# A change to a kernel

A Trainium2 kernel in raw Bass. Each change is traced through the code before it is run; then its result is given, and at the end why.

## The inputs

From the reference program:

~~~python
D_MODEL = 1024
BATCH = 1
SEQ = 256
DEPTH = 1
CHUNK = 64
N_META = 16
META_PAD = CHUNK - N_META
D_MIX = D_MODEL
GLA_HEADS = 4
GLA_VAL = D_MIX // 2
GLA_DV = GLA_VAL // GLA_HEADS
GLA_KEY = GLA_VAL // 2
GLA_DK = GLA_KEY // GLA_HEADS
GLA_GATE_RANK = 16
GLA_TAU = 16.0
SSD_INNER = D_MIX - GLA_VAL
SSD_HEADDIM = 64
SSD_HEADS = SSD_INNER // SSD_HEADDIM
SSD_GROUPS = 2
SSD_HEADS_PER_GROUP = SSD_HEADS // SSD_GROUPS
SSD_STATE = 128
SSD_CONV = 4
SSD_CONV_CH = SSD_INNER + 2 * SSD_GROUPS * SSD_STATE
IN_SPLITS = (GLA_KEY, GLA_KEY, GLA_VAL, GLA_VAL, GLA_GATE_RANK, SSD_INNER, SSD_CONV_CH, SSD_HEADS)
D_IN_PROJ = sum(IN_SPLITS)
N_EXPERTS = 32
TOP_K = 4
D_FF = D_MODEL
SWIGLU_LIMIT = 7.0
SWIGLU_ALPHA = 1.702
MOE_BLOCK = 256
DEEPNORM_ALPHA = (2.0 * DEPTH) ** 0.25
DEEPNORM_BETA = (8.0 * DEPTH) ** -0.25
LN_EPS = 1e-5
RMS_EPS = 1e-6
kernel_name = "hymba_gla_ssd_deepnorm_moe"
~~~

The reference program's inputs, by name, type and shape:

~~~text
x: float32 [1, 256, 1024]
meta_tokens: float32 [16, 1024]
ln_in_g: float32 [1024]
ln_in_b: float32 [1024]
w_in: float32 [1, 1024, 3096]
gla_w_a2: float32 [1, 16, 256]
gla_b_a: float32 [1, 256]
gla_norm_g: float32 [1, 512]
ssd_conv_w: float32 [1, 4, 1024]
ssd_conv_b: float32 [1, 1024]
ssd_dt_bias: float32 [1, 8]
ssd_a_log: float32 [1, 8]
ssd_d: float32 [1, 8]
ssd_norm_g: float32 [1, 512]
w_out: float32 [1, 1024, 1024]
ln1_g: float32 [1, 1024]
ln1_b: float32 [1, 1024]
router_w: float32 [1, 1024, 32]
router_b: float32 [1, 32]
moe_w_gate: float32 [1, 32, 1024, 1024]
moe_w_up: float32 [1, 32, 1024, 1024]
moe_b_gate: float32 [1, 32, 1024]
moe_b_up: float32 [1, 32, 1024]
moe_w_down: float32 [1, 32, 1024, 1024]
moe_b_down: float32 [1, 32, 1024]
ln2_g: float32 [1, 1024]
ln2_b: float32 [1, 1024]
~~~

## The kernel

This version passes the check below. Parts that the changes do not touch are left out, as marked.

~~~python
import concourse.bass as bass
from concourse import mybir
from contextlib import ExitStack
F32 = mybir.dt.float32
BF16 = mybir.dt.bfloat16
I32 = mybir.dt.int32
U32 = mybir.dt.uint32
ALU = mybir.AluOpType
ACT = mybir.ActivationFunctionType
AX_X = mybir.AxisListType.X
P = 128
D = 1024
KT = D // P
SEQ = 256
NT = SEQ // P
META = 16
TOK = META + SEQ
CHUNK = 64
NCH = SEQ // CHUNK
GKEY, GVAL, GH, GDK, GDV, GRANK = 256, 512, 4, 64, 128, 16
TAU = 16.0
SIN, SHD, SHEADS, SGRP, SST, NCONV = 512, 64, 8, 2, 128, 4
XBC = SIN + 2 * SGRP * SST
XC = XBC // P
NE, FF = 32, 1024
LIMIT, SALPHA = 7.0, 1.702
DN_ALPHA = 2.0 ** 0.25
LN_EPS, RMS_EPS = 1e-5, 1e-6
C_Q, C_K, C_V, C_OG, C_A1, C_Z = 0, 256, 512, 1024, 1536, 1552
C_XBC, C_DT = C_Z + SIN, C_Z + SIN + XBC
MH = (slice(0, META), slice(64, 64 + META))
MH1 = 64 + META
SR = 64 + GRANK + SHEADS
HK, HV = GKEY // 2, GVAL // 2
RING = 16
UW = 2048
UPE = 3 * D * FF // (P * UW)
UNROLL = 4
ROUNDS = NE // UNROLL
SPARE = 3
S_AT = (UNROLL - 1) * UPE
SL = 64
NJ = SEQ // SL
MAXX = NT * P * 4 // SL
W_ORDER = [C_XBC + 256 * i for i in range(4)] + [C_K, C_V, C_V + 256, C_Q, C_Z, C_Z + 256, C_OG, C_OG + 256]
U_XBC, U_K, U_V, U_Q, U_Z, U_OG, U_OUT = 0, 4, 5, 7, 8, 10, 12
def build(nc, x, meta, ln_in_g, ln_in_b, w_in, gla_w_a2, gla_b_a, gla_norm_g, ssd_conv_w, ssd_conv_b,
          ssd_dt_bias, ssd_a_log, ssd_d, ssd_norm_g, w_out, ln1_g, ln1_b, router_w, router_b,
          w_gate, w_up, b_gate, b_up, w_down, b_down, ln2_g, ln2_b, out):
    with ExitStack() as ctx:
        def sb(name, shape, dt=F32):
            return ctx.enter_context(nc.sbuf_tensor(name, shape, dt))
        def sem(name):
            return ctx.enter_context(nc.semaphore(name))
        ring = sb("ring", [P, RING, UW])
        arena = sb("arena", [P, 19392])
        bank = [ctx.enter_context(nc.psum_tensor(f"bank{i}", [P, 512], F32)) for i in range(8)]
        def cut(at, *shape, parts=P, dt=F32):
            n = 1
            for s in shape:
                n *= s
            words = n if dt in (F32, I32, U32) else n // 2
            v = arena[0:parts, at:at + words]
            if dt is not F32:
                v = v.bitcast(dt)
            if len(shape) == 2:
                v = v.rearrange("p (a b) -> p a b", a=shape[0])
            if len(shape) == 3:
                v = v.rearrange("p (a b c) -> p a b c", a=shape[0], b=shape[1])
            return v
        xh = cut(0, NT, D)
        metah = cut(2048, D, parts=META)
        k_m = cut(2048, GKEY // 2, parts=MH1)
        v_m = cut(2176, GVAL // 2, parts=MH1)
        la_m = cut(2432, GKEY // 2, parts=MH1)
        hT = cut(3072, KT, TOK)
        mixT = cut(3072, KT, SEQ)
        h1T = cut(3072, KT, SEQ)
        lnbc = cut(5248, 2, D)
        normg = cut(7296, D)
        v_t = cut(8320, NT, GVAL)
        og = cut(8320, NT, GVAL)
        k_t = cut(9344, NT, GKEY)
        tmp = cut(9856, NT, GKEY)
        z_t = cut(9344, NT, SIN)
        o_n = cut(10368, NT, GVAL)
        la = cut(10368, NT, GKEY)
        expD = cut(10880, GKEY // 2, parts=MH1)
        qT = cut(11136, 2, SEQ)
        cacc = cut(11648, 2, TOK)
        csig = cut(12192, 2, TOK)
        CT = cut(12736, SGRP, SEQ)
        xs = cut(13248, 3, SIN)
        y1 = cut(14784, NT, SIN)
        Bt = cut(15808, 3, SGRP * SST)
        Sg = cut(16576, NCH + 1, 2, GDV)
        prow = cut(16576, P, parts=72)
        w_a2e = cut(16704, GKEY, parts=SR)
        w_small = cut(16960, KT, 24)
        Ss = cut(17856, 3, SIN)
        sT = cut(17856, TOK, parts=SR)
        b_dn = cut(11648, D, parts=NE)
        rw = cut(12672, KT, NE)
        rb = cut(12928, NE)
        eid = cut(13100, NE)
        bparts = cut(13248, 2, FF, parts=96, dt=BF16)
        braw = cut(16576, 2, FF, parts=96)
        spare = [cut(at, 2, D) for at in (8320, 16576, 5248)]
        xT = cut(3072, 2, KT, SL)
        a_c = cut(4096, 512)
        s_c = cut(4608, 512)
        u_c = cut(11136, 512)
        hidT = cut(10368, 4, P)
        y_s = cut(14784, 512)
        GT = cut(15296, SEQ, parts=NE)
        selG = cut(7296, 2, NT, P)
        sel = cut(7808, 2, NT, SL)
        selGT = cut(15808, SEQ)
        oh = cut(16064, 2, SL, parts=96, dt=BF16)
        iota = cut(18624, NJ, P)
        tri_s = cut(12960, P)
        z2 = cut(11648, NT, D)
        logit = cut(2048, NT, NE)
        top8 = cut(2112, NT, 8)
        idx8 = cut(2128, NT, 8, dt=U32)
        idxf = cut(2144, NT, 4)
        onehot = cut(2160, NT, 4, NE)
        ghot = cut(2416, NT, 4, NE)
        mask = cut(2672, NT, NE)
        gate = cut(2736, NT, NE)
        posm = cut(2802, NT, NE)
        gate4 = cut(2868, NT, 8)
        flag = cut(8064, 3, NE, parts=1)
        rank = cut(8160, 3 * NE, parts=1)
        xcount = cut(8256, 1, parts=1, dt=I32)
        xlist2 = cut(8260, 2, MAXX, parts=1, dt=I32)
        xlist = xlist2[:, 0, :]
        flag_e = cut(9344, 3, NE, parts=1)
        flag_j = cut(9440, 3, NE, parts=1)
        xlf = cut(9536, 2, MAXX, parts=1)
        xscr = cut(9568, 3 * NE, parts=1)
        small = sb("small", [P, 336])
        o = [0]
        def sm(*shape):
            n = 1
            for s in shape:
                n *= s
            v = small[:, o[0]:o[0] + n]
            o[0] += n
            if len(shape) == 2:
                v = v.rearrange("p (a b) -> p a b", a=shape[0])
            return v
        stats = sm(2, 6)
        mv = sm(3, 2)
# ... lines 155 to 180 left out
        landed = [sem(f"landed{s}") for s in range(RING)]
        spare_in = sem("spare_in")
        unit_used = sem("unit_used")
        half_used = sem("half_used")
# ... lines 185 to 194 left out
        z_ps, z_sig, z_ok, og_ps, og_sig = sem("z_ps"), sem("z_sig"), sem("z_ok"), sem("og_ps"), sem("og_sig")
        y_mid, ssq, rms_in, rms, mix_y, o_ok, mix_o = sem("y_mid"), sem("ssq"), sem("rms_in"), sem("rms"), sem("mix_y"), sem("o_ok"), sem("mix_o")
        mixT_ps, mixT_act, mixT_dve, wout_ps = sem("mixT_ps"), sem("mixT_act"), sem("mixT_dve"), sem("wout_ps")
        var1, rstd1, h1_hat, h1_ok, h1T_ps, h1T_act, h1T_dve, logit_ps = (sem("var1"), sem("rstd1"), sem("h1_hat"), sem("h1_ok"), sem("h1T_ps"),
                                                                          sem("h1T_act"), sem("h1T_dve"), sem("logit_ps"))
        top_ok, gexp, mask_ok, pos_ps, GT_ps, GT_ok = sem("top_ok"), sem("gexp"), sem("mask_ok"), sem("pos_ps"), sem("GT_ps"), sem("GT_ok")
        iota_ok, residual_ok, bparts_ok, list_ok = sem("iota_ok"), sem("residual_ok"), sem("bparts_ok"), sem("list_ok")
        sel_ok, selG_ok, gath_ps, xT_ok, selT_ps, selGT_ok = sem("sel_ok"), sem("selG_ok"), sem("gath_ps"), sem("xT_ok"), sem("selT_ps"), sem("selGT_ok")
        g_ps, u_ps, a_ok, sig_ok, u_ok, as_ok, hid_ok = sem("g_ps"), sem("u_ps"), sem("a_ok"), sem("sig_ok"), sem("u_ok"), sem("as_ok"), sem("hid_ok")
        hidT_ps, hidT_ok, d_ps, yd_ok = sem("hidT_ps"), sem("hidT_ok"), sem("d_ps"), sem("yd_ok")
        scat = [sem(f"scat{t}") for t in range(NT)]
        var2, rstd2, fin = sem("var2"), sem("rstd2"), sem("fin")
        def linker(eng, s):
            n = [0]
            def link(ins):
                n[0] += 1
                ins.then_inc(s, 1)
                eng.wait_ge(s, n[0])
            return link
        def unit_src(e, u):
            m = (w_gate, w_up, w_down)[u // (UPE // 3)]
            q = u % (UPE // 3)
            return m[0, e].rearrange("(k p) n -> p k n", p=P)[:, 2 * q:2 * q + 2, :] if isinstance(e, int) else \
                m[0, bass.ds(e, 1)].rearrange("a (k p) n -> p (a k) n", p=P)[:, 2 * q:2 * q + 2, :]
        def slot(s):
            return ring[:, s, :].rearrange("p (k n) -> p k n", k=2)
        def ring_at(it, i):
            if isinstance(it, int) and it == ROUNDS - 1 and i >= S_AT:
                return None if i < S_AT + SPARE else i - SPARE
            return i
        block = ctx.enter_context(nc.Block())
        @block.sync
        def _(sp):
            for t in range(NT):
                sp.dma_start(xh[:, t, :], x[0, t * P:(t + 1) * P, :]).then_inc(x_in[t], 16)
            sp.dma_start(prow[0:8, :], ln_in_g.rearrange("(c p) -> c p", p=P)).then_inc(params_in, 16)
            sp.dma_start(prow[8:16, :], ln_in_b.rearrange("(c p) -> c p", p=P)).then_inc(params_in, 16)
            sp.dma_start(prow[16:48, :], ssd_conv_w[0].rearrange("j (c p) -> (j c) p", p=P)).then_inc(params_in, 16)
            sp.dma_start(prow[48:56, :], ssd_conv_b[0].rearrange("(c p) -> c p", p=P)).then_inc(params_in, 16)
            sp.dma_start(prow[56:64, :], ln1_g[0].rearrange("(c p) -> c p", p=P)).then_inc(params_in, 16)
            sp.dma_start(prow[64:72, :], ln1_b[0].rearrange("(c p) -> c p", p=P)).then_inc(params_in, 16)
            for n, c0 in enumerate(W_ORDER):
                sp.dma_start(ring[:, n, :].rearrange("p (k n) -> p k n", k=KT),
                             w_in[0, :, c0:c0 + 256].rearrange("(k p) n -> p k n", p=P)).then_inc(landed[n], 16)
                if n == 3:
                    sp.dma_start(w_small[:, :, 0:GRANK], w_in[0, :, C_A1:C_A1 + GRANK].rearrange("(k p) n -> p k n", p=P)).then_inc(small_in, 16)
                    sp.dma_start(w_small[:, :, GRANK:24], w_in[0, :, C_DT:C_DT + SHEADS].rearrange("(k p) n -> p k n", p=P)).then_inc(small_in, 16)
                    sp.wait_ge(zeroed, 1)
                    sp.dma_start(w_a2e[0:GRANK, :], gla_w_a2[0]).then_inc(small_in, 16)
                    sp.dma_start(w_a2e[64:64 + GRANK, :], gla_w_a2[0]).then_inc(small_in, 16)
                    sp.dma_start(w_a2e[24:25, :], gla_b_a).then_inc(small_in, 16)
                    sp.dma_start(dtb, ssd_dt_bias.broadcast_to([P, SHEADS])).then_inc(small_in, 16)
                    sp.dma_start(alog, ssd_a_log.broadcast_to([P, SHEADS])).then_inc(small_in, 16)
                    sp.dma_start(dskip, ssd_d.broadcast_to([P, SHEADS])).then_inc(small_in, 16)
            sp.dma_start(lnbc[:, 0, :], ln_in_g.rearrange("(a n) -> a n", a=1).broadcast_to([P, D])).then_inc(lnin_in, 16)
            sp.dma_start(lnbc[:, 1, :], ln_in_b.rearrange("(a n) -> a n", a=1).broadcast_to([P, D])).then_inc(lnin_in, 16)
            sp.dma_start(normg[:, 0:GVAL], gla_norm_g.broadcast_to([P, GVAL])).then_inc(normg_in, 16)
            sp.dma_start(normg[:, GVAL:D], ssd_norm_g.broadcast_to([P, SIN])).then_inc(normg_in, 16)
            for n in range(4):
                sp.dma_start(ring[:, U_OUT + n, :].rearrange("p (k n) -> p k n", k=KT),
                             w_out[0, :, 256 * n:256 * n + 256].rearrange("(k p) n -> p k n", p=P)).then_inc(landed[U_OUT + n], 16)
            w_used = [(conv_ps, 2), (conv_ps, 4), (conv_ps, 6), (conv_ps, 8), (k_ps, 1), (v_ps, 3), (v_ps, 3), (q_ps, 1),
                      (half_used, 1), (z_ps, 2), (half_used, 2), (og_ps, 2), (wout_ps, 3), (wout_ps, 3), (wout_ps, 4), (wout_ps, 4)]
            def load_spare(q):
                sp.dma_start(spare[q], unit_src(NE - 1, q)).then_inc(spare_in, 16)
            def experts(it):
                first = isinstance(it, int) and it == 0
                for i in range(UPE * UNROLL):
                    at = ring_at(it, i)
                    if at is None:
                        continue
                    before = at - RING
                    if first and i == U_OUT:
                        sp.wait_ge(mixT_ps, 4)
                        load_spare(0)
                        sp.wait_ge(bparts_ok, 1)
                        load_spare(1)
                    if first and before < 0:
                        sp.wait_ge(*w_used[i])
                    else:
                        k, u = before // UPE, before % UPE
                        m, q = u // 4, u % 4
                        if q == 3:
                            sp.wait_ge((g_ps, u_ps, d_ps)[m], it * UNROLL + (k + 1))
                        else:
                            sp.wait_ge(unit_used, (it * UNROLL + k) * 9 + (3 * m + q + 1))
                    sp.dma_start(slot(at % RING), unit_src(it * UNROLL + i // UPE, i % UPE)).then_inc(landed[at % RING], 16)
                    if first and i == RING - 1:
                        sp.wait_ge(h1_ok, NT)
                        load_spare(2)
            experts(0)
            with sp.Fori(1, ROUNDS - 1) as it:
                experts(it)
            experts(ROUNDS - 1)
            sp.wait_ge(g_ps, NE)
            sp.dma_start(lnbc[:, 0, :], ln2_g.broadcast_to([P, D])).then_inc(ln2_in, 16)
            sp.dma_start(lnbc[:, 1, :], ln2_b.broadcast_to([P, D])).then_inc(ln2_in, 16)
            sp.wait_ge(list_ok, 1)
            nx = sp.value_load(xcount[0:1, 0:1], min_val=0, max_val=MAXX)
            with sp.If(nx > 0):
                sp.wait_ge(list_ok, 2)
                with sp.Fori(0, nx) as i:
                    sp.wait_ge(d_ps, i + NE)
                    e = sp.value_load(xlist[0:1, bass.ds(i, 1)], min_val=0, max_val=NE - 1)
                    for u in range(UPE):
                        sp.dma_start(slot(u), unit_src(e, u)).then_inc(landed[u], 16)
            for t in range(NT):
                sp.wait_ge(fin, 2 * t + 1)
                sp.dma_start(out[0, t * P:(t + 1) * P, 0:512], z2[:, t, 0:512]).then_inc(out_done, 16)
        @block.gpsimd
        def _(pool):
            link = linker(pool, pool_step)
            link(nc.gpsimd.memset(ident[:, :], 0.0))
            nc.gpsimd.affine_select(out=ident[:, :], in_=ident[:, :], compare_op=ALU.not_equal, fill=1.0,
                                    base=0, pattern=[[-1, P]], channel_multiplier=1).then_inc(consts, 1)
            nc.gpsimd.memset(ones[:, :], 1.0).then_inc(consts, 1)
            link(nc.gpsimd.memset(tri[:, :], 1.0 / TAU))
            link(nc.gpsimd.affine_select(out=tri[:, :], in_=tri[:, :], compare_op=ALU.is_gt, fill=0.0,
                                         base=0, pattern=[[-1, P]], channel_multiplier=1))
            nc.gpsimd.memset(tri[CHUNK:P, 0:CHUNK], 0.0).then_inc(consts, 1)
            for c in range(XC):
                pool.wait_ge(csig_ok, c + 1)
                if c < 6:
                    dst, at = cacc[:, c % 2, :], slice(0, TOK)
                else:
                    dst, at = CT[:, c - 6, :], slice(META, TOK)
                nc.gpsimd.tensor_tensor(dst, cacc[:, c % 2, at], csig[:, c % 2, at], ALU.mult).then_inc(silu, 1)
# ... lines 322 to 335 left out
            pool.wait_ge(o_ps, 2)
            nc.gpsimd.iota(iota[:, :, :].rearrange("p j (h s) -> p j h s", h=2), [[SL, NJ], [0, 2], [1, SL]], base=0,
                           channel_multiplier=0, allow_small_or_imprecise_dtypes=True).then_inc(iota_ok, 1)
            link(nc.gpsimd.memset(eid, 0.0))
            for q in range(3):
                v = eid[NE * q:NE * (q + 1), 0:NE]
                link(nc.gpsimd.affine_select(out=v, in_=v, compare_op=ALU.not_equal, fill=1.0, base=0, pattern=[[-1, NE]],
                                             channel_multiplier=1))
# ... lines 344 to 356 left out
        def _(act):
            link = linker(act, act_step)
            act.dma_start(metah[:, :], meta).then_inc(meta_in, 16)
            def inv_sqrt(src, dst, wait_for, n, done):
                act.wait_ge(wait_for, n)
                link(nc.scalar.activation(dst, src, ACT.Ln))
                nc.scalar.activation(dst, dst, ACT.Exp, scale=-0.5).then_inc(done, 1)
            def mixT_evac(b, kt):
                nc.scalar.activation(mixT[:, kt:kt + 2, :].rearrange("p a n -> p (a n)"), b[:, :], ACT.Copy).then_inc(mixT_act, 1)
            inv_sqrt(vtmp, rstd, var_in, 1, rstd_in)
            act.wait_ge(pcol_ok, 1)
# ... lines 368 to 371 left out
            def c_evac(c):
                act.wait_ge(cT_ps, c + 1)
                b = bank[7] if c % 2 == 0 else bank[3]
                dst, at = (xs, c * P) if c < 4 else (Bt, (c - 4) * P)
                nc.scalar.activation(dst[:, 0:NT, at:at + P], b[:, 0:2 * P].rearrange("p (t n) -> p t n", t=NT), ACT.Copy)
                nc.scalar.activation(dst[0:META, 2, at:at + P], b[0:META, 2 * P:3 * P], ACT.Copy).then_inc(cT_ok, 1)
            for c in range(XC):
                act.wait_ge(conv, c + 1)
# ... lines 380 to 384 left out
            act.wait_ge(sT_ps, 1)
            nc.scalar.activation(sT[0:24, :], bank[0][0:24, 0:TOK], ACT.Copy)
            nc.scalar.activation(sT[64:SR, :], bank[0][64:SR, 0:TOK], ACT.Copy).then_inc(sT_ok, 1)
            act.wait_ge(dtx_ok, 1)
            act.wait_ge(small_in, 128)
# ... lines 390 to 418 left out
            for t in range(NT):
                act.wait_ge(v_ps, t + 1)
                nc.scalar.activation(v_t[:, t, :], bank[(5, 7)[t]][:, :], ACT.Copy).then_inc(v_ok, 1)
            act.wait_ge(v_ps, 3)
            for m in MH:
                ins = nc.scalar.activation(v_m[m, :], bank[3][m, 0:HV], ACT.Copy)
            ins.then_inc(v_ok, 1)
            act.wait_ge(q_ps, 1)
            nc.scalar.activation(qT[:, :, :].rearrange("p a n -> p (a n)"), bank[5][:, :], ACT.Copy, scale=GDK ** -0.5).then_inc(q_ok, 1)
            for t in range(NT):
                act.wait_ge(z_ps, t + 1)
# ... lines 430 to 462 left out
            def og_sigmoid(t):
                act.wait_ge(og_ps, t + 1)
                nc.scalar.activation(og[:, t, :], bank[(6, 7)[t]][:, :], ACT.Sigmoid).then_inc(og_sig, 1)
            og_sigmoid(0)
            og_sigmoid(1)
            act.wait_ge(mixT_ps, 1)
            mixT_evac(bank[0], 4)
            act.wait_ge(mixT_ps, 2)
            mixT_evac(bank[5], 6)
            act.wait_ge(mixT_ps, 3)
            mixT_evac(bank[6], 0)
            for t in range(NT):
                inv_sqrt(vtmp[:, t:t + 1], rstd[:, t:t + 1], var1, t + 1, rstd1)
                act.wait_ge(h1T_ps, 2 * t + 1)
                for kt in range(4):
                    nc.scalar.activation(h1T[:, kt, t * P:(t + 1) * P], bank[(0, 6)[t]][:, kt * P:(kt + 1) * P], ACT.Identity,
                                         bias=pcol[:, 64 + kt:65 + kt], scale=pcol[:, 56 + kt:57 + kt]).then_inc(h1T_act, 1)
            act.wait_ge(top_ok, 1)
            for t in range(NT):
                ins = nc.scalar.activation(gate4[:, t, 0:4], top8[:, t, 0:4], ACT.Exp, bias=gmax[:, t:t + 1])
            ins.then_inc(gexp, 1)
            act.wait_ge(GT_ps, 1)
            nc.scalar.activation(GT, bank[6][0:NE, 0:SEQ], ACT.Copy).then_inc(GT_ok, 1)
            def xT_evac(n, par, done):
                act.wait_ge(gath_ps, n + 1)
                if done is not None:
                    act.wait_ge(u_ps, done)
                nc.scalar.activation(xT[:, par, :, :].rearrange("p k s -> p (k s)"), bank[7][:, :], ACT.Copy).then_inc(xT_ok, 1)
            def tile(n, par, first, ahead):
                act.wait_ge(a_ok, n + 1)
                nc.scalar.activation(s_c, a_c, ACT.Sigmoid, scale=SALPHA).then_inc(sig_ok, 1)
                if ahead:
                    xT_evac(n + 1, 1 - par, None if first else n)
                act.wait_ge(selT_ps, n + 1)
                nc.scalar.activation(selGT, bank[6][:, 0:SEQ], ACT.Copy).then_inc(selGT_ok, 1)
                act.wait_ge(hidT_ps, n + 1)
                if not first:
                    act.wait_ge(d_ps, n)
                nc.scalar.activation(hidT[:, :, :].rearrange("p c n -> p (c n)"), bank[7][:, :], ACT.Copy).then_inc(hidT_ok, 1)
            xT_evac(0, 0, None)
            for k in range(UNROLL):
                tile(k, k % 2, k == 0, True)
            with act.Fori(1, ROUNDS - 1) as it:
                for k in range(UNROLL):
                    tile(it * UNROLL + k, k % 2, False, True)
            for k in range(UNROLL):
                tile(NE - UNROLL + k, k % 2, False, k < UNROLL - 1)
            act.wait_ge(list_ok, 1)
            nx = act.value_load(xcount[0:1, 0:1], min_val=0, max_val=MAXX)
            with act.If(nx > 0):
                with act.Fori(0, nx) as i:
                    xT_evac(i + NE, 0, i + NE)
                    tile(i + NE, 0, False, False)
            inv_sqrt(vtmp[:, 0:NT], rstd[:, 0:NT], var2, 1, rstd2)
            for t in range(NT):
# ... lines 518 to 521 left out
        def _(pe):
# ... lines 523 to 525 left out
            def keep_clock(b, n):
                for _ in range(n):
                    tr(b[:, 0:P], ident[:, :], ident[:, :])
            def wslot(n, kt, a=0, b=256):
                return ring[:, n, :].rearrange("p (k n) -> p k n", k=KT)[:, kt, a:b]
            pe.wait_ge(consts, 3)
            pe.wait_ge(params_in, 96)
# ... lines 533 to 535 left out
            for kt in range(KT):
                if kt >= 4:
                    pe.wait_ge(hT_act if kt % 2 == 0 else hT_dve, kt // 2 - 1)
                b = bank[kt % 4]
                tr(b[:, 0:META], metah[:, kt * P:(kt + 1) * P], ident[0:META, 0:META])
# ... lines 541 to 546 left out
            def c_transposes(c):
                b = bank[7] if c % 2 == 0 else bank[3]
                pe.wait_ge(silu, c + 1)
                if c == 0:
                    pe.wait_ge(pcol_ok, 1)
                if c >= 2:
                    pe.wait_ge(cT_ok, c - 1)
                src = cacc[:, c % 2, :]
                for t in range(NT):
                    tr(b[:, t * P:(t + 1) * P], src[:, META + t * P:META + (t + 1) * P], ident[:, :])
                tr(b[0:META, 2 * P:3 * P], src[:, 0:META], ident[:, :]).then_inc(cT_ps, 1)
# ... lines 558 to 573 left out
            def token_major(outs, n):
                for t in range(NT):
                    for kt in range(KT):
                        ins = mm(outs[t], hT[:, kt, META + t * P:META + (t + 1) * P], wslot(n, kt), start=kt == 0, stop=kt == KT - 1)
                return ins
            def meta_rows(dst, cols, slots):
                for kt in range(KT):
                    for m, (n, a) in zip(MH, slots):
                        ins = mm(dst[m, :], hT[:, kt, 0:META], wslot(n, kt, a, a + cols), start=kt == 0, stop=kt == KT - 1)
                return ins
            pe.wait_ge(landed[U_K], 16)
            pe.wait_ge(conv, 7)
# ... lines 586 to 633 left out
            def ssd_update(c):
                b = bank[ssd_banks[c]]
                for g in range(SGRP):
                    if c == 0:
                        k, w = Bt[0:META, 2, g * SST:(g + 1) * SST], xs[0:META, 2, g * 256:(g + 1) * 256]
                    else:
                        r = CHUNK * ((c - 1) % 2)
                        k, w = Bt[r:r + CHUNK, (c - 1) // 2, g * SST:(g + 1) * SST], xs[r:r + CHUNK, (c - 1) // 2, g * 256:(g + 1) * 256]
                    ins = mm(b[:, g * 256:(g + 1) * 256], k, w, start=True, stop=True)
                ins.then_inc(us_ps, 1)
# ... lines 644 to 648 left out
            for i in range(2):
                for kt in range(KT):
                    ins = mm(bank[5][:, i * SEQ:(i + 1) * SEQ], wslot(U_Q, kt, i * P, (i + 1) * P), hT[:, kt, META:TOK],
                             start=kt == 0, stop=kt == KT - 1)
            ins.then_inc(q_ps, 1)
            pe.wait_ge(v_ok, 3)
            def gla_update(c):
                b, at = (bank[7], 0) if c == 0 else (bank[3] if c % 2 else bank[2], ((c - 1) // 2) * 256)
                for h in range(GH):
                    if c == 0 and h == 2:
                        link(ins)
                    dst = b[64 * (h % 2):64 * (h % 2) + 64, at + (h // 2) * GDV:at + (h // 2 + 1) * GDV]
                    if c == 0:
                        m, i = MH[h // 2], h % 2
                        kk, vv = k_m[m, i * GDK:(i + 1) * GDK], v_m[m, i * GDV:(i + 1) * GDV]
                    else:
                        r = CHUNK * ((c - 1) % 2)
                        kk, vv = k_t[r:r + CHUNK, (c - 1) // 2, h * GDK:(h + 1) * GDK], v_t[r:r + CHUNK, (c - 1) // 2, h * GDV:(h + 1) * GDV]
                    ins = mm(dst, kk, vv, start=True, stop=True)
                return ins
            gla_update(0).then_inc(ug_ps, 1)
            for c in (1, 3):
# ... lines 671 to 690 left out
            def ssd_out(c):
                pe.wait_ge(Ss_ok, c + 1)
                r = CHUNK * ((c - 1) % 2)
                b = bank[(4, 1)[(c - 1) // 2]]
                for g in range(SGRP):
                    ins = mm(b[r:r + CHUNK, g * 256:(g + 1) * 256], CT[:, g, (c - 1) * CHUNK:c * CHUNK], Ss[:, c % 3, g * 256:(g + 1) * 256],
                             start=True, stop=True)
                ins.then_inc(y_ps, 1)
            pe.wait_ge(silu, XC)
            pe.wait_ge(Ss_ok, 3)
            def gla_out(hb):
                for c in range(1, NCH + 1):
                    r = CHUNK * ((c - 1) % 2)
                    t = (c - 1) // 2
                    for i in range(2):
                        q = qT[64 * hb:64 * hb + 64, i, (c - 1) * CHUNK:c * CHUNK]
                        ins = mm(bank[3 - hb][r:r + CHUNK, t * 256 + i * GDV:t * 256 + (i + 1) * GDV], q,
                                 Sg[64 * hb:64 * hb + 64, c, i, :], start=True, stop=True)
                ins.then_inc(o_ps, 1)
# ... lines 710 to 715 left out
            def mix_transposes(b, src, kts):
                for j, kt in enumerate(kts):
                    for t in range(NT):
                        at = (kt % 4) * P
                        ins = tr(b[:, j * SEQ + t * P:j * SEQ + (t + 1) * P], src[:, t, at:at + P], ident[:, :])
                ins.then_inc(mixT_ps, 1)
            for hf in range(2):
# ... lines 723 to 735 left out
            def out_part(t, kts, first):
                for nb in range(2):
                    b = bank[((1, 4), (2, 3))[t][nb]]
                    for kt in kts:
                        ins = mm(b[:, :], mixT[:, kt, t * P:(t + 1) * P],
                                 ring[:, U_OUT + 2 * nb:U_OUT + 2 * nb + 2, kt * 256:(kt + 1) * 256],
                                 start=first and kt == kts[0], stop=(not first) and kt == kts[-1], skip_group_check=True)
                    if not first:
                        ins.then_inc(wout_ps, 1)
# ... lines 745 to 756 left out
            for t in range(NT):
# ... lines 758 to 771 left out
                if t == 0:
                    keep_clock(bank[1], 18)
            ins.then_inc(logit_ps, 1)
            keep_clock(bank[1], 18)
            pe.wait_ge(mask_ok, 1)
# ... lines 777 to 787 left out
            def start_sums():
                pe.wait_ge(GT_ok, 1)
                for t in range(NT):
                    for h in range(2):
                        mm(bank[2 * t + h][:, :], GT[:, t * P:(t + 1) * P], b_dn[:, h * 512:(h + 1) * 512], start=True, stop=False,
                           skip_group_check=True)
            def add_residual():
                pe.wait_ge(residual_ok, 1)
                for t in range(NT):
                    for h in range(2):
                        mm(bank[2 * t + h][:, :], residual[:, :], xh[:, t, h * 512:(h + 1) * 512], start=False, stop=False,
                           skip_group_check=True)
            def gather(n, par):
                pe.wait_ge(sel_ok, n + 1)
                for kt in range(KT):
                    for t in range(NT):
                        ins = mm(bank[7][:, kt * SL:(kt + 1) * SL], xh[:, t, kt * P:(kt + 1) * P], sel[:, par, t, :], start=t == 0, stop=t == 1)
                ins.then_inc(gath_ps, 1)
            def scatter(n, t):
                pe.wait_ge(yd_ok, n + 1)
                for h in range(2):
                    ins = mm(bank[2 * t + h][:, :], selGT[h * SL:(h + 1) * SL, t * P:(t + 1) * P], y_s[h * SL:(h + 1) * SL, :],
                             start=False, stop=False, skip_group_check=True)
                ins.then_inc(scat[t], 1)
            def tile(n, par, first, unit_at, arrived, gathers, scatters):
                def hidden(m, b, free, done):
                    if not first:
                        pe.wait_ge(free, n)
                    for h in range(2):
                        mm(b[h * SL:(h + 1) * SL, :], oh[:, par, :], bparts[:, m, h * 512:(h + 1) * 512], start=True, stop=False)
                    for q in range(4):
                        arrived(4 * m + q)
                        for k in range(2):
                            kt = 2 * q + k
                            for h in range(2):
                                ins = mm(b[h * SL:(h + 1) * SL, :], xT[:, par, kt, :], unit_at(4 * m + q)[:, k, h * 512:(h + 1) * 512],
                                         start=False, stop=kt == KT - 1)
                        ins.then_inc(done if q == 3 else unit_used, 1)
                pe.wait_ge(selG_ok, n + 1)
                pe.wait_ge(xT_ok, n + 1)
                hidden(0, bank[4], a_ok, g_ps)
                if gathers:
                    gather(n + 1, 1 - par)
                if scatters:
                    scatter(n - 1, 0)
                hidden(1, bank[5], u_ok, u_ps)
                if scatters:
                    scatter(n - 1, 1)
                if first:
                    start_sums()
                for t in range(NT):
                    ins = tr(bank[6][:, t * P:(t + 1) * P], selG[:, par, t, :], ident[:, :])
                ins.then_inc(selT_ps, 1)
                if gathers:
                    pe.wait_ge(xT_ok, n + 2)
                pe.wait_ge(hid_ok, n + 1)
                for c in range(4):
                    ins = tr(bank[7][:, c * P:(c + 1) * P], u_c[:, c * P:(c + 1) * P], ident[:, :])
                ins.then_inc(hidT_ps, 1)
                pe.wait_ge(selGT_ok, n + 1)
                pe.wait_ge(hidT_ok, n + 1)
                for q in range(4):
                    arrived(8 + q)
                    for k in range(2):
                        kt = 2 * q + k
                        for h in range(2):
                            ins = mm(bank[6][h * SL:(h + 1) * SL, :], hidT[:, kt % 4, (kt // 4) * SL:(kt // 4 + 1) * SL],
                                     unit_at(8 + q)[:, k, h * 512:(h + 1) * 512], start=kt == 0, stop=kt == KT - 1)
                    ins.then_inc(d_ps if q == 3 else unit_used, 1)
            def experts(it):
                for k in range(UNROLL):
                    def unit_at(u):
                        at = ring_at(it, UPE * k + u)
                        return spare[u] if at is None else slot(at % RING)
                    def arrived(u):
                        at = ring_at(it, UPE * k + u)
                        if at is None:
                            pe.wait_ge(spare_in, 16 * SPARE)
                        else:
                            pe.wait_ge(landed[at % RING], it * (UPE * UNROLL // RING * 16) + (2 + at // RING) * 16)
                    n = it * UNROLL + k
                    first, last = (isinstance(n, int) and n == m for m in (0, NE - 1))
                    tile(n, k % 2, first, unit_at, arrived, not last, not first)
            pe.wait_ge(h1_ok, NT)
            gather(0, 0)
            pe.wait_ge(bparts_ok, 1)
            experts(0)
            with pe.Fori(1, ROUNDS - 1) as it:
                experts(it)
            add_residual()
            experts(ROUNDS - 1)
            for t in range(NT):
                scatter(NE - 1, t)
            pe.wait_ge(list_ok, 1)
            nx = pe.value_load(xcount[0:1, 0:1], min_val=0, max_val=MAXX)
            with pe.If(nx > 0):
                with pe.Fori(0, nx) as i:
                    gather(i + NE, 0)
                    def arrived(u):
                        uses = 1 + (NE * UPE - SPARE + RING - 1 - u) // RING
                        pe.wait_ge(landed[u], i * 16 + (uses + 1) * 16)
                    tile(i + NE, 0, False, slot, arrived, False, False)
# ... lines 890 to 892 left out
        def _(dve):
# ... lines 894 to 904 left out
            def refine(y, v, t):
                link(tt(t, y, y, ALU.mult))
                link(tt(t, t, v, ALU.mult))
                link(ts(t, t, -0.5, 1.5, ALU.mult, ALU.add))
                link(tt(y, y, t, ALU.mult))
            def moments(src, n, t):
                for i in range(2):
                    last = nc.vector.bn_stats(stats[0:n, i, :], src[:, i * 512:(i + 1) * 512])
                link(last)
                link(nc.vector.bn_aggr(mv[0:n, t, :], stats[0:n, :, :]))
# ... lines 915 to 918 left out
            moments(metah[:, :], META, 2)
            ts(vtmp, mv[:, :, 1], LN_EPS, None, ALU.add).then_inc(var_in, 1)
            dve.wait_ge(pcol_ps, 1)
            copy(pcol, bank[7][:, 0:72]).then_inc(pcol_ok, 1)
# ... lines 923 to 949 left out
            dve.wait_ge(dt_e, 1)
            link(ts(dt_c, dt_a, 1.0, None, ALU.add))
            link(ts(dt_w, dt_c, -1.0, None, ALU.add))
            link(tt(dt_w, dt_a, dt_w, ALU.subtract))
            link(nc.vector.reciprocal(dt_c, dt_c))
# ... lines 955 to 978 left out
            def ssd_scan(c):
                dve.wait_ge(us_ps, c + 1)
                if c == 0:
                    copy(Ss[:, 0, :], bank[1][:, :]).then_inc(Ss_ok, 1)
                    return
                dve.wait_ge(Ss_ok, c)
                if c == NCH:
                    dve.wait_ge(y_ps, 1)
                new = Ss[:, c % 3, :]
                link(tt(new.rearrange("p (h q) -> p h q", h=SHEADS), Ss[:, (c - 1) % 3, :].rearrange("p (h q) -> p h q", h=SHEADS),
                        decs[:, c - 1, :].unsqueeze(2).broadcast_to([P, SHEADS, SHD]), ALU.mult))
                tt(new, new, bank[ssd_banks[c]][:, :], ALU.add).then_inc(Ss_ok, 1)
# ... lines 991 to 994 left out
            for c in range(1, NCH + 1):
                dve.wait_ge(ug_ps, 2 if c % 2 else 3)
                dve.wait_ge(Sg_ok, c)
                b, at = bank[3] if c % 2 else bank[2], ((c - 1) // 2) * 256
                for i in range(2):
                    ins = stt(Sg[:, c, i, :], Sg[:, c - 1, i, :], decg[:, i * 4 + c - 1:i * 4 + c], b[:, at + i * GDV:at + (i + 1) * GDV],
# ... lines 1001 to 1045 left out
            def h1T_evac(t):
                dve.wait_ge(h1T_ps, 2 * t + 2)
                for j in range(4):
                    kt = 4 + j
                    ts(h1T[:, kt, t * P:(t + 1) * P], bank[(5, 7)[t]][:, j * P:(j + 1) * P], pcol[:, 56 + kt:57 + kt],
                       pcol[:, 64 + kt:65 + kt], ALU.mult, ALU.add).then_inc(h1T_dve, 1)
            dve.wait_ge(h_ok, NT)
            for t in range(NT):
# ... lines 1054 to 1059 left out
                link(nc.vector.bn_aggr(mv[:, t, :], stats[:, :, :]))
                ts(vtmp[:, t:t + 1], mv[:, t, 1:2], LN_EPS, None, ALU.add).then_inc(var1, 1)
                if t == 1:
                    h1T_evac(0)
# ... lines 1064 to 1068 left out
            dve.wait_ge(late_in, 48)
            dve.wait_ge(logit_ps, 1)
            link(tt(logit, bank[4][:, 0:NT * NE].rearrange("p (t e) -> p t e", t=NT), rb.unsqueeze(1).broadcast_to([P, NT, NE]), ALU.add))
            for t in range(NT):
                ins = nc.vector.max(top8[:, t, :], logit[:, t, :])
            link(ins)
            ts(gmax, top8[:, :, 0], -1.0, None, ALU.mult).then_inc(top_ok, 1)
            for t in range(NT):
                ins = nc.vector.max_index(idx8[:, t, :], top8[:, t, :], logit[:, t, :])
# ... lines 1078 to 1094 left out
            link(stt(posm[:, :, 0:NE], bank[5][:, 0:NT * NE].rearrange("p (t e) -> p t e", t=NT), 1.0, mask, ALU.add, ALU.mult))
            link(ts(posm[:, :, 0:NE], posm[:, :, 0:NE], -1.0, None, ALU.add))
            dve.wait_ge(mask_ok, 2)
            def select(done, e, par, j=0):
                if done is not None:
                    dve.wait_ge(gath_ps, done)
                    dve.wait_ge(u_ps, done)
                    dve.wait_ge(selT_ps, done)
                at = (slice(e, e + 1) if isinstance(e, int) else bass.ds(e, 1))
                jj = j if isinstance(j, int) else bass.ds(j, 1)
                slots = iota[:, jj, :] if isinstance(j, int) else iota[:, jj, :].rearrange("p a s -> p (a s)")
                for t in range(NT):
                    ins = ts(sel[:, par, t, :], slots[:, 0:SL], posm[:, t, at], None, ALU.is_equal)
                ins.then_inc(sel_ok, 1)
                for t in range(NT):
                    ts(selG[:, par, t, :], slots, posm[:, t, at], gate[:, t, at], ALU.is_equal, ALU.mult)
                ts(oh[:, par, :], ones[0:96, 0:SL], eid[0:96, at], None, ALU.mult).then_inc(selG_ok, 1)
            select(None, 0, 0)
            for j in range(1, NJ):
                ins = ts(flag[:, j - 1, :], bank[5][0:1, 2 * NE:3 * NE], float(SL * j), None, ALU.is_gt)
            link(ins)
            flagf = flag[:, :, :].rearrange("p j e -> p (j e)")
            link(nc.vector.tensor_tensor_scan(rank, flagf, ones[0:1, 0:3 * NE], 0.0, ALU.add, ALU.mult))
            copy(xcount, rank[:, 3 * NE - 1:3 * NE]).then_inc(list_ok, 1)
            def tile(n, par, first, after):
                if after is not None:
                    select(None if first else n, after, 1 - par)
                dve.wait_ge(g_ps, n + 1)
                ts(a_c, bank[4][:, :], LIMIT, None, ALU.min).then_inc(a_ok, 1)
                dve.wait_ge(u_ps, n + 1)
                if not first:
                    dve.wait_ge(hidT_ps, n)
                ts(u_c, bank[5][:, :], LIMIT, -LIMIT, ALU.min, ALU.max).then_inc(u_ok, 1)
                dve.wait_ge(sig_ok, n + 1)
                tt(a_c, a_c, s_c, ALU.mult).then_inc(as_ok, 1)
                dve.wait_ge(u_ok, n + 1)
                dve.wait_ge(as_ok, n + 1)
                stt(u_c, u_c, 1.0, a_c, ALU.add, ALU.mult).then_inc(hid_ok, 1)
                dve.wait_ge(d_ps, n + 1)
                if not first:
                    dve.wait_ge(scat[1], n)
                copy(y_s, bank[6][:, :]).then_inc(yd_ok, 1)
            for k in range(UNROLL):
                tile(k, k % 2, k == 0, k + 1)
            with dve.Fori(1, ROUNDS - 1) as it:
                for k in range(UNROLL):
                    tile(it * UNROLL + k, k % 2, False, it * UNROLL + (k + 1))
            for n in range(NE - UNROLL, NE):
                tile(n, n % 2, False, n + 1 if n < NE - 1 else None)
            nx = dve.value_load(xcount[0:1, 0:1], min_val=0, max_val=MAXX)
            with dve.If(nx > 0):
                dve.wait_ge(scat[1], NE)
                link_x = [0]
                def lx(ins):
                    link_x[0] += 1
                    ins.then_inc(xstep, 1)
                    dve.wait_ge(xstep, link_x[0])
                for j in range(1, NJ):
                    ts(flag_j[:, j - 1, :], flag[:, j - 1, :], float(j), None, ALU.mult)
                lx(tt(flag_e[:, :, :], flag[:, :, :], iota[0:1, 0, 0:NE].unsqueeze(1).broadcast_to([1, 3, NE]), ALU.mult))
                for i in range(MAXX):
# ... lines 1156 to 1166 left out
            for t in range(NT):
# ... lines 1168 to 1171 left out
                link(nc.vector.bn_aggr(mv[:, t, :], stats[:, :, :]))
            ts(vtmp[:, 0:NT], mv[:, 0:NT, 1], LN_EPS, None, ALU.add).then_inc(var2, 1)
            for t in range(NT):
                for h in range(2):
# ... lines 1176 to 1185 left out
_INS = ["x", "meta_tokens", "ln_in_g", "ln_in_b", "w_in", "gla_w_a2", "gla_b_a", "gla_norm_g", "ssd_conv_w", "ssd_conv_b",
        "ssd_dt_bias", "ssd_a_log", "ssd_d", "ssd_norm_g", "w_out", "ln1_g", "ln1_b", "router_w", "router_b",
        "moe_w_gate", "moe_w_up", "moe_b_gate", "moe_b_up", "moe_w_down", "moe_b_down", "ln2_g", "ln2_b"]
def kernel(**inputs):
# ... lines 1190 to 1194 left out
    for name in _INS:
        a = np.ascontiguousarray(inputs[name])
        arrays[f"in_{name}"] = a
        args.append(nc.dram_tensor(f"in_{name}", a.shape, mybir.dt.from_np(a.dtype), kind="ExternalInput").ap())
    args.append(nc.dram_tensor("out_h", (1, SEQ, D), F32, kind="ExternalOutput").ap())
# ... lines 1200 to 1202 left out
~~~

## The check

Each version is built for the chip and then run in the instruction-level simulator with its race detector on. The run must end, and the outputs must be finite and agree with the reference within bounds. A version can fail by a data race, a semaphore race, a deadlock, NaN or inf, wrong values, a read of memory that it has not written, or a refusal by the build. The simulator fills memory that was never written with NaN and refuses most reads of bytes that still belong to an earlier tile. The race detector takes semaphore waits and drains, with what follows from them, as order. Queue order serves between TensorE's matmuls and transposes, except in the row-tile case below; on another engine it does not order a compute instruction's write after an earlier compute instruction's read, whatever the distance. It also counts as data races, when nothing orders them, two engines on one PSUM bank and 32-partition quadrant, reads included; two matmuls from different row tiles of one tiling mode into one bank and quadrant; and two Pool instructions in which different Q7 cores both read or both write the same 16 partitions, the cores being counted from each operand's start partition. A wait on an engine's compute instruction covers its earlier compute instructions. Most reads of SBUF or PSUM bytes last written under another tensor's name are refused, padding included.

## Change 1, to the kernel above

~~~diff
--- before.py
+++ after.py
@@ -37,8 +37,7 @@
 UPE = 3 * D * FF // (P * UW)
 UNROLL = 4
 ROUNDS = NE // UNROLL
-SPARE = 3
-S_AT = (UNROLL - 1) * UPE
+SPARE = 4
 SL = 64
 NJ = SEQ // SL
 MAXX = NT * P * 4 // SL
@@ -102,21 +101,21 @@
         b_dn = cut(11648, D, parts=NE)
         rw = cut(12672, KT, NE)
         rb = cut(12928, NE)
-        eid = cut(13100, NE)
+        eid = cut(13184, NE)
         bparts = cut(13248, 2, FF, parts=96, dt=BF16)
         braw = cut(16576, 2, FF, parts=96)
-        spare = [cut(at, 2, D) for at in (8320, 16576, 5248)]
-        xT = cut(3072, 2, KT, SL)
-        a_c = cut(4096, 512)
-        s_c = cut(4608, 512)
+        spare = [cut(at, 2, D) for at in (8320, 16576, 3072, 5248)]
+        xT = [cut(at, KT, SL) for at in (2048, 12672)]
+        a_c = cut(14272, 512)
+        s_c = cut(15808, 512)
         u_c = cut(11136, 512)
         hidT = cut(10368, 4, P)
         y_s = cut(14784, 512)
         GT = cut(15296, SEQ, parts=NE)
         selG = cut(7296, 2, NT, P)
         sel = cut(7808, 2, NT, SL)
-        selGT = cut(15808, SEQ)
-        oh = cut(16064, 2, SL, parts=96, dt=BF16)
+        selGT = cut(10880, SEQ)
+        oh = cut(15552, 2, SL, parts=96, dt=BF16)
         iota = cut(18624, NJ, P)
         tri_s = cut(12960, P)
         z2 = cut(11648, NT, D)
@@ -219,8 +218,8 @@
         def slot(s):
             return ring[:, s, :].rearrange("p (k n) -> p k n", k=2)
         def ring_at(it, i):
-            if isinstance(it, int) and it == ROUNDS - 1 and i >= S_AT:
-                return None if i < S_AT + SPARE else i - SPARE
+            if isinstance(it, int) and it == ROUNDS - 1:
+                return None if i < SPARE else i - SPARE
             return i
         block = ctx.enter_context(nc.Block())
         @block.sync
@@ -256,7 +255,7 @@
             w_used = [(conv_ps, 2), (conv_ps, 4), (conv_ps, 6), (conv_ps, 8), (k_ps, 1), (v_ps, 3), (v_ps, 3), (q_ps, 1),
                       (half_used, 1), (z_ps, 2), (half_used, 2), (og_ps, 2), (wout_ps, 3), (wout_ps, 3), (wout_ps, 4), (wout_ps, 4)]
             def load_spare(q):
-                sp.dma_start(spare[q], unit_src(NE - 1, q)).then_inc(spare_in, 16)
+                sp.dma_start(spare[q], unit_src(NE - UNROLL, q)).then_inc(spare_in, 16)
             def experts(it):
                 first = isinstance(it, int) and it == 0
                 for i in range(UPE * UNROLL):
@@ -280,13 +279,15 @@
                             sp.wait_ge(unit_used, (it * UNROLL + k) * 9 + (3 * m + q + 1))
                     sp.dma_start(slot(at % RING), unit_src(it * UNROLL + i // UPE, i % UPE)).then_inc(landed[at % RING], 16)
                     if first and i == RING - 1:
+                        sp.wait_ge(logit_ps, 1)
+                        load_spare(2)
                         sp.wait_ge(h1_ok, NT)
-                        load_spare(2)
+                        load_spare(3)
             experts(0)
             with sp.Fori(1, ROUNDS - 1) as it:
                 experts(it)
             experts(ROUNDS - 1)
-            sp.wait_ge(g_ps, NE)
+            sp.wait_ge(g_ps, NE - UNROLL + 1)
             sp.dma_start(lnbc[:, 0, :], ln2_g.broadcast_to([P, D])).then_inc(ln2_in, 16)
             sp.dma_start(lnbc[:, 1, :], ln2_b.broadcast_to([P, D])).then_inc(ln2_in, 16)
             sp.wait_ge(list_ok, 1)
@@ -487,7 +488,7 @@
                 act.wait_ge(gath_ps, n + 1)
                 if done is not None:
                     act.wait_ge(u_ps, done)
-                nc.scalar.activation(xT[:, par, :, :].rearrange("p k s -> p (k s)"), bank[7][:, :], ACT.Copy).then_inc(xT_ok, 1)
+                nc.scalar.activation(xT[par][:, :, :].rearrange("p k s -> p (k s)"), bank[7][:, :], ACT.Copy).then_inc(xT_ok, 1)
             def tile(n, par, first, ahead):
                 act.wait_ge(a_ok, n + 1)
                 nc.scalar.activation(s_c, a_c, ACT.Sigmoid, scale=SALPHA).then_inc(sig_ok, 1)
@@ -820,7 +821,7 @@
                         for k in range(2):
                             kt = 2 * q + k
                             for h in range(2):
-                                ins = mm(b[h * SL:(h + 1) * SL, :], xT[:, par, kt, :], unit_at(4 * m + q)[:, k, h * 512:(h + 1) * 512],
+                                ins = mm(b[h * SL:(h + 1) * SL, :], xT[par][:, kt, :], unit_at(4 * m + q)[:, k, h * 512:(h + 1) * 512],
                                          start=False, stop=kt == KT - 1)
                         ins.then_inc(done if q == 3 else unit_used, 1)
                 pe.wait_ge(selG_ok, n + 1)
~~~

### Trace

1. Hunks in order.
 - Constants: `SPARE = 4`, `S_AT` removed.
 - Arena: `eid` to 13184; `spare` becomes four buffers (8320, 16576, 3072, 5248); `xT` becomes two buffers (2048, 12672); `a_c` 14272, `s_c` 15808, `selGT` 10880, `oh` 15552.
 - `ring_at`: in the last round, i < 4 gives None and every other i gives i - 4.
 - `load_spare`: source expert becomes `NE - UNROLL`, that is 28.
 - SP: the third spare now waits `logit_ps`, the fourth waits `h1_ok`. The ln2 reload waits `g_ps` 29.
 - ACT and PE: indexing of `xT` becomes `xT[par]`.

2. Arena extents. `xT[0]` is 2048..2560, `xT[1]` 12672..13184, `eid` 13184..13216, `bparts` 13248..14272, `a_c` 14272..14784, `y_s` 14784..15296, `GT` 15296..15552, `oh` 15552..15616, `s_c` 15808..16320, `hidT` 10368..10880, `selGT` 10880..11136, `u_c` 11136..11648. `spare[2]` is 3072..5120 and `spare[3]` 5248..7296, just below `selG`. None of these expert-phase buffers overlap. All sit below 19392, and total space does not grow.

3. Does `xT[0]` destroy live router data? It covers `logit`, `top8`, `idx8`, `idxf`, `onehot` and the start of `ghot`. `mask` starts at 2672, `gate` at 2736, `posm` at 2802, so those read later survive. The write needs `act.wait_ge(gath_ps, n + 1)`. PE raises that after `sel_ok`, which DVE raises after `dve.wait_ge(mask_ok, 2)`. Some gate lines are left out, but the printed path places the overwrite after the selection starts.

4. Does `xT[1]` hit `rw`, `rb` or `tri_s`? ACT writes it after `gath_ps` 2. The PE router products precede that gather in PE order, and `rb` is read by DVE before `sel_ok`. Closed by the `gath_ps` wait.

5. Does `eid` at its new place clobber live `CT`? It lies in `CT[:, 1, 192:224]`, chunk 4, which `ssd_out(4)` reads. Pool writes `eid` after `pool.wait_ge(o_ps, 2)`. The call order on PE is left out. However, the unchanged `iota` at 18624..19136, written after that same wait, already overlaps `Ss[:, 1, 256:512]`, which `ssd_out(4)` also reads. For the original to be race-free, `ssd_out(4)` must therefore be ordered before that `iota` write, and so before `eid`, which Pool writes behind it. This closes by inference from the unchanged lines.

6. Is the load of `spare[2]` over `h1T` ordered? SP now runs `sp.wait_ge(logit_ps, 1)` first, and that increment follows the last logit matmul. The Trainium skill's TensorE page says MATMULs complete in program order, so all reads of `h1T` have finished. The new wait depends on routing work before the experts, not on any later SP load in the printed lines, so no cycle is visible. `spare[3]` over `lnbc` keeps the `h1_ok` wait.

7. Are the spares the units that PE reads? For it = 7, k = 0, u = 0..3, `ring_at` gives None, and PE reads `spare[u]` after `spare_in` 64. Four loads of 16 reach 64, from expert 28, gate units 0..3. This matches. The ln2 reload waits `g_ps` 29, raised after unit 3 of tile 28, the only reader of `spare[3]`.

8. PE's landed counts, last round: i = 4 has at = 0 and waits `landed[0]` for 7·48 + 2·16 = 368. Slot 0 had 1 initial load plus 21 in rounds 0 to 6, so its 23rd load brings 368. For i = 20, at = 16, the target is 384, the 24th load. For i = 47, at = 43, slot 11, the target is 400, its 25th. These agree. In the extra experts, uses = 1 + (384 - 4 + 15 - u)//16 = 25 for u = 0..11, matching 380 ring loads.

9. SP's reuse waits, first and middle rounds. In round 0 at i = 16, before = 0 and the wait is `unit_used` 1, for unit 0, which occupies slot 0. In a middle round at i = 0, before = -16, k = -2, u = 8, matching the previous round's i = 32 in slot 0. Here ring positions equal unit numbers, so these waits name the actual reader.

10. SP's reuse waits, last round, negative `before`. For i = 4, at = 0, before = -16, the wait is for tile 26's unit 8, round 6's last occupant of slot 0. For i = 19, at = 15, before = -1, the wait is `d_ps` 28, tile 27's last unit. Both are right because the previous round has no shift.

11. Last round, `before` not negative. The question is whether `before` still equals the unit that occupies the slot. For i = 20, at = 16 and before = 0. The lines `k, u = before // UPE, before % UPE` give k = 0, u = 0, m = 0, q = 0. SP waits `unit_used` for (28 + 0)·9 + 1 = 253, the release of tile 28's gate unit 0, which was in `spare[0]`. It then runs `sp.dma_start(slot(at % RING), ...)` into slot 0. Slot 0 holds at = 0, which is i = 4: tile 28's up unit 0. PE reads that in `hidden(1, ...)`, after gate units 1, 2 and 3, and its release is `unit_used` 28·9 + 4 = 256.

12. Could something else order that DMA after the reads of i = 4? Between i = 19 and i = 20 SP meets only the `unit_used` 253 wait. The `d_ps` 28 wait concerns tile 27. PE's read waits `landed[0]` ≥ 368, which does not hold back the later load. The next SP waits come after the i = 20 DMA has been issued. So nothing orders the slot 0 write against PE's read.

13. The old code escaped this. Its shifted units began at at = 36 and ended at 44, so `before` was at most 28, below the old shift point 36, where at equals i. In the new code every `before` from 0 to 27 is off by four. For i = 32, at = 28, before = 12, SP waits tile 29's gate unit 0, though slot 12 holds i = 16, tile 29's up unit 0. For the last, i = 47, at = 43, before = 27, it waits for i = 27 while slot 11 holds i = 31.

14. Remaining places: `xT[par]` views have the same shape as before (128 x 512 written, 64 columns per kt). `oh` keeps its bf16 96-partition view. `z2` at 11648..13696 still overwrites only expert data, after the last scatters. Nothing there comes ahead of round 7.

15. Forecast: the early relocations appear ordered, and semaphore totals let the program progress. The last round's refills overwrite ring slots four units too soon, first at i = 20 into slot 0 against tile 28's up unit 0. The missing order exists on every schedule, so the race detector should report it before any output comparison could show wrong weights.

Verdict before the run: it fails with a data race (chance of passing: 3 in 100).

### Result

The version failed with a data race.

~~~text
RaceCondition: Single-core race (core 0)
WRITE(ring) without proper synchronization with prior op WRITE(ring) that updates landed0 to 368, but this WRITE only waited on landed0 >= 352. Both are SDMA packets (numbered per (queue, engine) ring, over the whole run, in the order their producers registered them): prior is packets on HWDGE queue of SP (qSPDynamicHW) engines 0,1,2,3,4,5,6,7,8,9,10,11,12,13,14,15 (#376 on engine 0); current is packets on HWDGE queue of SP (qSPDynamicHW) engines 0,1,2,3,4,5,6,7,8,9,10,11,12,13,14,15 (#392 on engine 0): same ring (engine 0), but no packet from #376 up to (not including) #392 carries DMB or WB, [cut]
Prior Instruction I-455 :  SP DMACopy wait:S[unit_used]>=241 out=[dt.float32@ring_set:[[32768, 128], [1024, 2], [1, 1024]]] in=[dt.float32@in_moe_w_up_set+29360128:[[1024, 128], [131072, 2], [1, 1024]]] queue=qSPDynamicHW mode=Copy oob_is_err=True cce_op=AluOpType.bypass single_packet=False ant_dge_precooked=True  update:S[landed0]+=16
Current Instruction I-487 :  SP DMACopy wait:S[unit_used]>=253 out=[dt.float32@ring_set:[[32768, 128], [1024, 2], [1, 1024]]] in=[dt.float32@in_moe_w_down_set+30408704:[[1024, 128], [131072, 2], [1, 1024]]] queue=qSPDynamicHW mode=Copy oob_is_err=True cce_op=AluOpType.bypass single_packet=False ant_dge_precooked=True  update:S[landed0]+=16
~~~

## Trying a fix

Steps 11 and 13 found this. I-487 is i = 20, expert 29's down unit 0, waiting `unit_used` 253; I-455 is i = 4, expert 28's up unit 0, raising `landed0` to 368. The refill needs 256, so nonnegative `before` needs the shift back. The message is cut.

~~~diff
--- before.py
+++ after.py
@@ -264,4 +264,6 @@
                         continue
                     before = at - RING
+                    if before >= 0:
+                        before += i - at
                     if first and i == U_OUT:
                         sp.wait_ge(mixT_ps, 4)
~~~

In the last round every nonnegative `before` becomes i - 16, the unit really held by the slot: i = 20 waits `unit_used` 256, and i = 47 waits `u_ps` 31. Other rounds add zero, and negative values still name round 6's units. No load or increment is added, and each wait names an earlier PE read, so no deadlock is expected. The remaining risk is a relocated buffer whose earlier users stand in left-out lines. Chance of passing: 88 in 100.

The patched version passed the check.

The run confirms that the patched waits satisfy the race detector and that no second fault shows; the patched version was not run on a chip. The patch cures the fault: each last-round refill waits for the release of the unit in its slot and for nothing later. Four spares, the shift and the relocations all stay, and the printed code shows no other place to mend.

## Why change 1 failed

`before` is a ring position, while `unit_used`, `g_ps`, `u_ps` and `d_ps` count units, so a position must be turned back into a unit before the wait. In the kernel above the shift began at position 36 and `before` ended at 28, so the two agreed. A chip would be exposed: the Trainium skill's DMA page says that the writes of two DMAs on one engine or queue are not ordered (not run).

The trace in hindsight. The forecast was right, and steps 11 to 13 decided it. The trace paired the early refill with PE's read; the message names the two loads, which the same wait leaves unordered. Step 10's wait recounts to 26·9 + 7 = 241, as printed for I-455. Steps 3 and 4 rested partly on left-out routing lines, and step 5 on an inference about `ssd_out(4)`. The patched version keeps those relocations and step 6's waits, so the check accepts them.

To carry over. When a change shifts which units occupy ring slots, check for each reload whether its reuse wait covers the last read of the slot's actual occupant, converting ring position back to unit number; landed counts that agree do not show this.
